# A change to a kernel

A Trainium2 kernel in Tile for eight cores. Each change is traced through the code before it is run; then its result is given, and at the end why.

## The inputs

From the reference program:

~~~python
D_MODEL = 1024
BATCH = 1
SEQ = 512
DEPTH = 2
GRID_W = 64
CTX_LEN = 256
N_MIXERS = 3
N_MOD = 9
D_FF = 2816
MACARON_W = 0.5
NORM_EPS = 1e-6
NEG_INF = -1e9
DA_HEADS = 8
DA_HEAD_DIM = 64
DA_Q_BLOCK = 128
ROPE_BASE = 10000.0
ROPE_PAIRS = DA_HEAD_DIM // 4
NA_HEADS = 16
NA_HEAD_DIM = D_MODEL // NA_HEADS
NA_ROWS = 8
NA_COLS = 16
RW_HEAD = 64
RW_HEADS = D_MODEL // RW_HEAD
RW_DECAY_LORA = 64
RW_AAA_LORA = 64
RW_GATE_LORA = 160
RW_LN_EPS = 64e-5
kernel_name = 'hybrid_diffattn_natten_rwkv7_dit'
_drawn_inputs = setup_float32
def setup_float32(seed: int = 0) -> dict:
    key = jax.random.key(0)
    ks = iter(jax.random.split(key, 48))
    f32 = jnp.float32
    D, F = D_MODEL, D_FF
    n_a, n_b, n_c = [len(range(m, DEPTH, N_MIXERS)) for m in range(N_MIXERS)]
    def nrm(shape, scale):
        return jax.random.normal(next(ks), shape, f32) * scale
    def gain(shape):
        return 1.0 + nrm(shape, 0.05)
    return {
        'x': nrm((BATCH, SEQ, D), 1.0),
        'c': nrm((BATCH, D), 1.0),
        'ctx': nrm((BATCH, CTX_LEN, D), 1.0),
        'c_ctx': nrm((D,), 1.0),
        'ada_w': nrm((DEPTH, D, N_MOD * D), 0.5 * D ** -0.5),
        'ada_b': nrm((DEPTH, N_MOD * D), 0.02),
        'norm_g': gain((DEPTH, 6, D)),
        'ffn_w_in': nrm((DEPTH, 2, D, 2 * F), D ** -0.5),
        'ffn_w_out': nrm((DEPTH, 2, F, D), F ** -0.5),
        'da_w_in': nrm((n_a, D, 3 * D), D ** -0.5),
        'da_w_out': nrm((n_a, D, D), D ** -0.5),
        'da_lambda': nrm((n_a, 4, DA_HEAD_DIM), 0.1),
        'da_subln_g': gain((n_a, 2 * DA_HEAD_DIM)),
        'na_w_in': nrm((n_b, D, 3 * D), D ** -0.5),
        'na_w_out': nrm((n_b, D, D), D ** -0.5),
        'na_rpb': nrm((n_b, NA_HEADS, 2 * NA_ROWS - 1, 2 * NA_COLS - 1), 0.2),
        'rw_mu': jax.random.uniform(next(ks), (n_c, 6, D), f32),
        'rw_w_in': nrm((n_c, D, 3 * D), D ** -0.5),
        'rw_w_out': nrm((n_c, D, D), D ** -0.5),
        'rw_w0': jax.random.uniform(next(ks), (n_c, 2, D), f32, -6.0, -1.0),
        'rw_w1': nrm((n_c, 2, D, RW_DECAY_LORA), D ** -0.5),
        'rw_w2': nrm((n_c, 2, RW_DECAY_LORA, D), 0.1 * RW_DECAY_LORA ** -0.5),
        'rw_a0': nrm((n_c, 2, D), 0.1),
        'rw_a1': nrm((n_c, 2, D, RW_AAA_LORA), D ** -0.5),
        'rw_a2': nrm((n_c, 2, RW_AAA_LORA, D), RW_AAA_LORA ** -0.5),
        'rw_g1': nrm((n_c, D, RW_GATE_LORA), D ** -0.5),
        'rw_g2': nrm((n_c, RW_GATE_LORA, D), RW_GATE_LORA ** -0.5),
        'rw_k_k': 0.85 + nrm((n_c, D), 0.05),
        'rw_k_a': gain((n_c, D)),
        'rw_r_k': nrm((n_c, RW_HEADS, RW_HEAD), 0.1),
        'rw_ln_g': gain((n_c, D)),
        'rw_ln_b': nrm((n_c, D), 0.02),
    }
def setup_float32(seed=0):
    import zlib
    import numpy as np
    out = dict(_drawn_inputs(seed))
    spreads = {}
    factors = {'da_subln_g': 3.453, 'na_rpb': 5.283}
    for name, (base, spread) in spreads.items():
        noise = np.random.default_rng([zlib.crc32(name.encode()), seed]).standard_normal(out[name].shape)
        drawn = base * np.exp(spread * noise) if base else spread * noise
        out[name] = __import__('jax').numpy.asarray(drawn.astype(out[name].dtype))
    for name, factor in factors.items():
        out[name] = (out[name] * factor).astype(out[name].dtype)
    return out
def setup_inputs():
    return {k: jnp.asarray(v).astype(jnp.bfloat16) for k, v in setup_float32(0).items()}
~~~

## The kernel

This version passes the check below. Parts that the changes do not touch are left out, as marked.

~~~python
import math
import numpy as np
import ml_dtypes
import concourse.bass as bass
from concourse import mybir
FP = mybir.dt.float32
BF = mybir.dt.bfloat16
ACT = mybir.ActivationFunctionType
ALU = mybir.AluOpType
AX = mybir.AxisListType
GROUPS = [list(range(8))]
EPS = 1e-6
FSH = 352
FCH = [(0, 128), (128, 128), (256, 96)]
LAM_INIT = 0.8 - 0.6 * math.exp(0.0)
WIN0 = [0, 8, 24, 32]
def input_shard_spec():
    ax = ("core_a", "core_b", "hbm")
    return {"x": (None, ax, None), "ctx": (None, ax, None)}
def _bf(a):
    return np.ascontiguousarray(a.astype(np.float32)).astype(ml_dtypes.bfloat16)
def _rope_tables():
    t = np.arange(512)
    pos = np.stack([t // 64, t % 64], axis=0).astype(np.float32)
    freq = (10000.0 ** (-np.arange(16, dtype=np.float32) / 16)).astype(np.float32)
    cos = np.zeros((128, 512), np.float32)
    sin = np.zeros((128, 512), np.float32)
    for p in range(128):
        axis, pair = (p % 64) // 32, p % 16
        ang = pos[axis] * freq[pair]
        cos[p], sin[p] = np.cos(ang), np.sin(ang)
    return cos, sin
def _perm():
    m = np.zeros((128, 128), np.float32)
    for d in range(128):
        if (d % 32) < 16:
            m[d + 16, d] = -1.0
        else:
            m[d - 16, d] = 1.0
    return m
def _window_onehot():
    w = np.zeros((32, 64, 32), np.float32)
    for c in range(64):
        start = min(max(c - 8, 0), 48)
        for k in range(32):
            kc = WIN0[c // 16] + k
            if start <= kc < start + 16:
                w[kc - c + 15, c, k] = 1.0
            else:
                w[31, c, k] = -1e9
    return w.reshape(32, 2048)
class Kern:
    def __init__(self, tc, ins, outs):
        self.tc, self.nc, self.ins, self.out = tc, tc.nc, ins, outs[0]
    def exchange(self, out, in_, stream, **pat):
        with self.tc.collective(replica_groups=GROUPS, shared_outs=[out], sems=1, stream=stream) as cc:
            inc = cc.remote_dma_broadcast_einops(out, in_, remote_sem=cc.sems[0], **pat)
            cc.wait_inc(cc.sems[0], inc, acquire=[out])
    def plan_loads(self):
        self.flight, self.window, self.limit, self.per = [], False, 620000, 1
        self.todo, self.have, self.gate, self.slots, self.tag_of, self.stop = [], {}, None, {}, {}, ("ada", "s", 0)
        self.plan_ada("p", 0, 0, 384)
        self.plan_win(0, 0)
        self.plan_wout(0, 0)
        self.plan_ada("q", 0, 3072, 384)
        self.plan_qkv("da", 0)
        self.plan_ada("s", 0, 6144, 384)
        self.plan_wo("da", 0)
        self.plan_win(0, 1)
        self.plan_wout(0, 1)
        self.plan_ada("r", 1, 0, 1152)
        self.plan_win(1, 0)
        self.plan_wout(1, 0)
        self.plan_qkv("na", 1)
        self.plan_wo("na", 1)
        self.plan_win(1, 1)
        self.plan_wout(1, 1)
    def plan(self, key, shape, tag, bufs, pieces):
        self.slots.setdefault(tag, bufs)
        def first():
            self.slots[tag] -= 1
            self.tag_of[key] = tag
            self.have[key] = self.wp.tile(shape, BF, name=tag, tag=tag, bufs=bufs)
        for i, f in enumerate(pieces):
            self.todo.append((key, tag, first if i == 0 else None, f))
    def after_gate(self, d):
        if self.gate is not None:
            self.tc.add_manual_dep(d.ins, self.gate.ins.name, mybir.DependencyInfo(mybir.DependencyClass.Sync, mybir.DependencyReason.DATA), reason="paced load")
    def pop(self, i=0):
        key, tag, first, f = self.todo.pop(i)
        if first:
            first()
        o, src = f(self.have[key])
        d = self.nc.sync.dma_start(out=o, in_=src)
        self.after_gate(d)
        size = math.prod(o.shape)
        if self.window:
            left = self.limit - size
            for f, n in reversed(self.flight):
                left -= n
                if left < 0:
                    self.tc.add_manual_dep(d.ins, f.ins.name, mybir.DependencyInfo(mybir.DependencyClass.Sync, mybir.DependencyReason.DATA), reason="loads in flight")
                    break
        self.flight.append((d, size))
    def tick(self, inst, n=1):
        n *= self.per
        self.gate = inst
        for _ in range(n):
            seen = set()
            for i, (key, tag, first, f) in enumerate(self.todo):
                if key == self.stop:
                    return
                if key not in seen and (first is None or (self.slots[tag] > 0 and tag not in seen)):
                    self.pop(i)
                    break
                seen |= {key, tag}
            else:
                return
    def done(self, *keys):
        for k in keys:
            self.slots[self.tag_of[k]] += 1
    def need(self, *keys):
        while True:
            i = next((i for i, t in enumerate(self.todo) if t[0] in keys), None)
            if i is None:
                break
            self.pop(i)
        r = [self.have[k] for k in keys]
        return r if len(r) > 1 else r[0]
    def plan_win(self, l, i):
        src = self.ins["ffn_w_in"][l, i].rearrange("(k p) f -> p k f", p=128)
        pc = []
        d = 4 - 2 * l
        for k in range(0, 8, d):
            for s in range(2):
                pc.append(lambda t, s=s, k=k: (t[:, k : k + d, s, :], src[:, k : k + d, bass.ds(self.pid * FSH + s * 2816, FSH)]))
        self.plan(("win", l, i), [128, 8, 2, FSH], "win", 2, pc)
    def plan_wout(self, l, i):
        src = self.ins["ffn_w_out"][l, i].rearrange("(r j) d -> j r d", j=FSH)
        for c, (o, n) in enumerate(FCH):
            k = 2 - l
            self.plan(("wout", l, i, c), [128, 8, 1024], "wout", 5, [
                lambda t, h=h, o=o, n=n: (t[0:n, h : h + k, :], src[o : o + n, h : h + k, :]) for h in range(0, 8, k)])
    def plan_qkv(self, name, l):
        src = self.ins[name + "_w_in"][0].rearrange("(k p) f -> p k f", p=128)
        self.plan(("wqkv", l), [128, 8, 3, 128], "wqkv", 1, [
            lambda t, s=s: (t[:, :, s, :], src[:, :, bass.ds(self.pid * 128 + s * 1024, 128)]) for s in range(3)])
    def plan_wo(self, name, l):
        srco = self.ins[name + "_w_out"][0].rearrange("(r p) d -> p r d", p=128)
        k = 2 - l
        self.plan(("wo", l), [128, 8, 1024], "wout", 5, [
            lambda t, h=h: (t[:, h : h + k, :], srco[:, h : h + k, :]) for h in range(0, 8, k)])
    def plan_ada(self, tag, l, off, per):
        src = self.ins["ada_w"][l].rearrange("(k p) f -> p k f", p=128)
        for j in range(0, per, 384):
            self.plan(("ada", tag, j // 384), [128, 8, 384], "ada", 3, [
                lambda t, j=j, k=k: (t[:, k : k + 4, :], src[:, k : k + 4, bass.ds(self.pid * per + off + j, 384)]) for k in (0, 4)])
    def ada_part(self, nw, tag, j, bias, M, between=None):
        nc = self.nc
        w = self.need(("ada", tag, j))
        n = 3 * nw
        ps = self.ps.tile([128, 16, 2], FP, name="adaps", tag="st")
        for i in range(3):
            for k in range(8):
                o = 128 * i
                nc.tensor.matmul(ps[:, i, :], w[:, k, o : o + 128], self.cT[:, k, :], start=(k == 0), stop=(k == 7))
        if j == 0:
            self.mine = self.cp.tile([128, n, 2], FP, name="adam" + tag)
        mine = self.mine
        with self.tc.high_priority():
            mi = nc.vector.tensor_copy(mine[:, 3 * j : 3 * j + 3, :], ps[:, 0:3, :])
        self.done(("ada", tag, j))
        if j < nw - 1:
            return
        every = self.cp.tile([128, 8, n, 2], FP, name="adae" + tag)
        self.exchange(every[:], mine[:], "m", repeat="R p n t -> S p R n t")
        if between:
            between(mi)
        with self.tc.high_priority():
            nc.vector.tensor_tensor(
                out=M, in0=every[:].rearrange("p r n t -> p (r n) t"),
                in1=bias.unsqueeze(2).to_broadcast([128, 8 * n, 2]), op=ALU.add)
    def derive(self, l, s, coef):
        nc, M, g = self.nc, self.M[l], self.gT
        A = self.cp.tile([128, 8, 2], FP, name=f"A{l}{s}")
        G = self.cp.tile([128, 8, 2], FP, name=f"G{l}{s}")
        m = lambda j: M[:, 8 * j : 8 * j + 8, :]
        gb = lambda j: g[:, 6 * l + j, :].unsqueeze(2).to_broadcast([128, 8, 2])
        nc.vector.scalar_tensor_tensor(out=A[:], in0=m(3 * s + 1), scalar=1.0, in1=gb(2 * s), op0=ALU.add, op1=ALU.mult)
        nc.vector.scalar_tensor_tensor(out=G[:], in0=m(3 * s + 2), scalar=coef, in1=gb(2 * s + 1), op0=ALU.mult, op1=ALU.mult)
        return A, m(3 * s), G
    def rsqrt(self, out, ms, scale, tag):
        n = ms.shape[-1]
        l = self.sp.tile([128, n], FP, name="lnm", tag="lnm" + tag)
        self.nc.scalar.activation(out=l[:], in_=ms, func=ACT.Ln, scale=scale, bias=self.eps[:])
        return self.nc.scalar.activation(out=out, in_=l[:], func=ACT.Exp, scale=-0.5)
    def rstd(self, sq, n, tag, ss=None):
        nc = self.nc
        if ss is None:
            ss = self.ps.tile([128, 512], FP, name="ss", tag="st")[:]
        for k in range(8):
            nc.tensor.matmul(ss[:, 0:n], self.ones1024[:], sq[:, k, :], start=(k == 0), stop=(k == 7))
        r = self.sp.tile([128, n], BF, name="rstd", tag="rstd" + tag)
        self.rsqrt(r[:], ss[:, 0:n], 1.0, tag)
        return r[:].unsqueeze(1).to_broadcast([128, 4, n])
    def bc(self, v, t, n):
        return v[:, :, t : t + 1].to_broadcast([128, v.shape[1], n])
    def square(self, st, src):
        sq = self.sp.tile([128, 8, st["n"]], BF, name="sq", tag="sq" + st["name"], bufs=1)
        self.nc.scalar.activation(out=sq[:, 0:4, :], in_=src[:, 0:4, :], func=ACT.Square)
        self.nc.scalar.activation(out=sq[:, 4:8, :], in_=src[:, 4:8, :], func=ACT.Square)
        return sq
    def start(self, st, s, late=False, ss=None):
# ... lines 214 to 218 left out
        with self.tc.high_priority():
            sq = self.square(st, h)
            ha = h
            eng = st.get("eng") or nc.vector
            if not late:
                ha = self.sp.tile([128, 8, n], BF, name="ha", tag="ha" + nm)
                eng.tensor_tensor(out=ha[:], in0=h[:], in1=self.bc(self.mods[s][0], t, n), op=ALU.mult)
            rb = self.rstd(sq, n, nm, ss)
            u = self.sp.tile([128, 8, n], BF, name="u", tag="u" + nm, bufs=1)
            st["ug"] = []
            step = 8 // nx
            for i in range(nx):
                for k in range(i * step, i * step + step, 4):
                    q = slice(k, k + 4)
                    prev = ui if k else None
                    ui = eng.tensor_tensor(out=u[:, q, :], in0=ha[:, q, :], in1=rb, op=ALU.mult)
                    if prev is not None:
                        self.order(prev, ui)
                    if not late:
                        ui = eng.tensor_tensor(out=u[:, q, :], in0=u[:, q, :], in1=st["B"][s][:, q, :], op=ALU.add)
                if nm == "c":
                    if i == 0:
                        both = self.xp.tile([128, nx, 8, step, n], BF, name="ug", tag="ugc")
                    ug = both[:, i]
                else:
                    ug = self.xp.tile([128, 8, step, n], BF, name="ug", tag=f"ug{nm}{i}")[:]
                self.exchange(ug, u[:, i * step : i * step + step, :], "m" if nm == "c" and i else nm + str(i), repeat="R p k f -> S p R k f")
                st["ug"].append(ug)
        st["u_i"] = ui
    def modulate(self, st, s, after=None, lo=0, hi=8):
        A, B, _ = self.mods[s]
        t = st["t"]
        with self.tc.high_priority():
            for k in range(lo, hi):
                v = self.ug(st, k)
                i = self.nc.vector.tensor_scalar(out=v, in0=v, scalar1=A[:, k, t : t + 1], scalar2=B[:, k, t : t + 1], op0=ALU.mult, op1=ALU.add)
                if after is not None:
                    self.order(after, i)
                after = i
        return i
    def ug(self, st, k):
        step = 8 // len(st["ug"])
        return st["ug"][k // step][:, :, k % step, :]
    def post(self, st, y, G, out=None, after=None):
        nc, h, n, t = self.nc, st["h"], st["n"], st["t"]
        nm = st["name"]
        with self.tc.high_priority():
            sq = self.square(st, y)
            yg = self.sp.tile([128, 8, n], BF, name="yg", tag="ha" + nm)
# ... lines 268 to 271 left out
            o = h if out is None else out
            eng = st.get("eng") or nc.vector
            for k in (0, 4):
                q = slice(k, k + 4)
                i = eng.tensor_tensor(out=yg[:, q, :], in0=yg[:, q, :], in1=rb, op=ALU.mult)
                if k:
                    self.order(ai, i)
                ai = eng.tensor_tensor(out=o[:, q, :], in0=h[:, q, :], in1=yg[:, q, :], op=ALU.add)
    def prep(self, s, sts):
        with self.tc.high_priority():
            self.mods[s] = self.derive(s[0], s[1], 1.0 if s[1] == 1 else 0.5)
            for st in sts:
                n, t, nm = st["n"], st["t"], st["name"]
                bx = self.sp.tile([128, 8, n], BF, name="Bx", tag="Bx" + nm)
                self.nc.gpsimd.tensor_copy(bx[:], self.bc(self.mods[s][1], t, n))
                st["B"][s] = bx
    def mm1(self, st, w, lo=0, hi=3, hooks={}, ticks=(1,) * 6):
        nc, n, nm = self.nc, st["n"], st["name"]
        N = 8 * n
# ... lines 291 to 293 left out
        for c in range(lo, hi):
            o, m = FCH[c]
            pss = [self.half(), self.half()]
            split = c == 0 and (len(st["ug"]) == 2 or st["s"] == (0, 0))
            if split:
                for s in range(2):
                    for k in range(4):
                        nc.tensor.matmul(pss[s][0:m, 0:N], w[:, k, s, o : o + m], self.ug(st, k), start=(k == 0), stop=False)
            for s in range(2):
# ... lines 303 to 305 left out
                if s == 0:
                    e = self.sp.tile([128, N], FP, name="sg", tag="sg" + nm)
# ... lines 308 to 312 left out
                if s == 0:
                    self.tick(mm, ticks[2 * c])
                    if 2 * c in hooks:
                        hooks[2 * c]()
            with self.tc.high_priority():
                st["hm_i"] = nc.vector.tensor_tensor(
                    out=hm[c // 2][0:m, :, c % 2, :], in0=ps[0:m, 0:N].rearrange("p (r f) -> p r f", r=8),
                    in1=e[0:m, :].rearrange("p (r f) -> p r f", r=8), op=ALU.mult)
            if c:
# ... lines 322 to 324 left out
                else:
                    g = self.xp.tile([128, 8, 3 - c, n], BF, name="hg", tag=f"hg{nm}{c}")
                    out = g[:]
                self.exchange(out, hm[c // 2][:], nm + str(c - 1), rearrange="R p S c f -> S p R c f")
                st["hg"][c // 2] = g
            self.tick(mm, ticks[2 * c + 1])
            if 2 * c + 1 in hooks:
                hooks[2 * c + 1]()
    def mm2_last(self, st, wk, hg, done):
        nc = self.nc
        w = self.need(*[wk + (c,) for c in range(3)])
        for a in range(2):
            y = self.ps.tile([128, 4, 64], FP, name="y", tag="y")
# ... lines 338 to 347 left out
    def mm2(self, st, wk, lo=0, hi=24, hooks={}, ticks=(), last=None):
        nc, n = self.nc, st["n"]
        if lo == 0:
            st["y"] = self.ps.tile([128, 8, 64], FP, name="y", tag="y")
# ... lines 352 to 367 left out
    def half(self):
        return self.pb.tile([128, 512], FP, name="half", tag="half", bufs=4, offset=0)
    def big(self, dims=(2, 512)):
        return self.pb.tile([128, *dims], FP, name="big", tag="big", bufs=2, offset=0)
    def order(self, first, then):
        self.tc.add_manual_dep(then.ins, first.ins.name, mybir.DependencyInfo(mybir.DependencyClass.NoSync, mybir.DependencyReason.DATA), reason="order")
    def warm(self, n, ps=None):
        if ps is None:
            ps = self.half()
        elif isinstance(ps, str):
            ps = self.ps.tile([128, 512], FP, name="warm", tag=ps)
        for i in range(n):
            self.nc.tensor.matmul(ps[:].rearrange("p (a b) -> p a b", a=4), self.ones1024[:], self.ones1024[:].unsqueeze(1).to_broadcast([128, 4, 128]), start=True, stop=True)
    def new_y(self):
        return self.ps.tile([128, 8, 64], FP, name="y", tag="y")
    def proj_T(self, ps, w, s, st, ticks=0):
        for k in range(8):
            mm = self.nc.tensor.matmul(ps, w[:, k, s, :], self.ug(st, k), start=(k == 0), stop=(k == 7))
        self.tick(mm, ticks)
    def proj_part(self, ps, w, s, st, a):
        for k in range(a, a + 4):
            self.nc.tensor.matmul(ps[:], w[:, k, s, :], self.ug(st, k), start=(k == 0), stop=(k == 7))
    def proj_KQ(self, pk, pq, w, st, between=None, mid=None):
        for a in (0, 4):
            if a and mid:
                mid()
            for s, ps in ((1, pk), (0, pq)):
                for k in range(a, a + 4):
                    self.nc.tensor.matmul(ps[:], w[:, k, s, :], self.ug(st, k), start=(k == 0), stop=(k == 7))
                if between and a and s:
                    between()
    def proj_V(self, V, slot, w, st):
        nc, n = self.nc, st["n"]
        g = 128 // n
        nch = 8 // g
        ps = self.ps.tile([128, 4, 128], FP, name="vps", tag="y")
        for i in range(nch):
            for k in range(8):
                for q in range(g):
                    nc.tensor.matmul(ps[n * q : n * q + n, i, :], self.ug(st, k)[:, g * i + q, :], w[:, k, 2, :], start=(k == 0), stop=(k == 7))
        nc.scalar.copy(out=V[:, slot : slot + nch, :], in_=ps[:, 0:nch, :])
    def window_V(self, V, slot, w, st):
        nc = self.nc
        ps = self.ps.tile([128, 512], FP, name="vT", tag="y")
        self.proj_T(ps[:], w, 2, st)
        vw = self.ap.tile([128, 4, 8, 32], BF, name="vw", tag="vw")
        src = ps[:].rearrange("p (r c) -> p r c", r=8)
        def copies():
            for b in (0, 2):
                o = ps[:, WIN0[b] : WIN0[b] + 32]
                two = bass.AP(o.tensor, o.offset, [list(o.ap[0]), [8, 2], [64, 8], [1, 32]])
                (nc.vector.tensor_copy if b else nc.scalar.copy)(out=vw[:, b : b + 2], in_=two)
        def turn():
            pt = self.ps.tile([128, 8, 128], BF, name="vt", tag="st")
            flat = vw[:].rearrange("p b r c -> p (b r c)")
            for j in range(8):
                nc.tensor.transpose(pt[:, j, :], flat[:, 128 * j : 128 * j + 128], self.ident[:])
            self.order(self.last_max, nc.vector.tensor_copy(V[:, slot : slot + 8, :], pt[:]))
        return copies, turn
    def out_proj(self, st, og, wo, y):
        nc, n = self.nc, st["n"]
        for r in range(8):
            for d in range(8):
                nc.tensor.matmul(y[:, d, 0:n], wo[:, r, 128 * d : 128 * d + 128], og[:, r, :],
                                 start=(r == 0 and d == 0), stop=(r == 7 and d == 7))
        return y[:, :, 0:n]
    def rope(self, ps, scale, dst, between=None):
        nc = self.nc
        raw = self.sp.tile([128, 512], BF, name="raw", tag="raw")
# ... lines 437 to 441 left out
        t1 = self.sp.tile([128, 512], BF, name="t1", tag="t1", bufs=1)
        nc.vector.tensor_tensor(out=t1[:], in0=raw[:], in1=self.cos[:], op=ALU.mult)
        t2 = self.sp.tile([128, 512], BF, name="t2", tag="sgx")
        nc.vector.tensor_tensor(out=t2[:], in0=rot[:], in1=self.sin[:], op=ALU.mult)
        nc.vector.tensor_tensor(out=dst, in0=t1[:], in1=t2[:], op=ALU.add)
    def softmax(self, S, nk, j, nm, sm, max=True):
        nc = self.nc
# ... lines 449 to 457 left out
        p = self.sp.tile([128, 768], BF, name="p", tag=f"p{j}")
        nc.scalar.activation(out=p[:, 0:nk], in_=S, func=ACT.Exp, bias=nm[:, j : j + 1], scale=1.0, accum_out=sm[:, j : j + 1])
        return p
    def diag(self, sm, j, ident, after=None):
        nc = self.nc
        c = self.sp.tile([128, 1], FP, name="cs", tag=f"cs{j}")
        i = nc.vector.reciprocal(out=c[:], in_=sm[:, j : j + 1])
        if after is not None:
            self.order(after, i)
        d = self.sp.tile([128, 128], BF, name="dg", tag=f"dg{j}")
        i = nc.vector.tensor_scalar(out=d[:], in0=ident[:], scalar1=c[:], scalar2=None, op0=ALU.mult)
        self.diags[j] = i
        return d, i
    def flush(self):
        if self.pending:
            f, self.pending = self.pending, None
            f()
    def diag_pair(self, sm, idents):
        ds = [self.diag(sm, 0, idents[0]), None]
        def second():
            ds[1] = self.diag(sm, 1, idents[1], self.last_max)
        self.pending = second
        return ds
    def da_scores(self, qT, qo, kT, nk, ticks, mid=None):
        nc = self.nc
        ps_ = []
        sm = self.sp.tile([128, 2], FP, name="sm", tag="sm")
        nm = self.sp.tile([128, 2], FP, name="nmax", tag="nmax")
        if nk <= 256:
            S = self.big()
# ... lines 488 to 492 left out
        else:
            for j in range(2):
                S = self.big((1024,))
# ... lines 496 to 500 left out
                for a in range(0, nk, 512):
                    b = min(a + 512, nk)
                    mm = nc.tensor.matmul(S[:, a:b], qT[lo, qo : qo + 128], kT[lo, a:b], start=True, stop=True)
                ps_.append(self.softmax(S[:, 0:nk], nk, j, nm, sm))
                if j == 0:
                    self.flush()
# ... lines 507 to 510 left out
    def da_turn(self, pd, nch):
# ... lines 512 to 514 left out
        pts = self.sp.tile([128, 8, 128], BF, name="pts", tag="pts")
        for a in range(0, nch, 3):
            b = min(a + 3, nch)
            pt = self.ps.tile([128, 4, 128], FP, name="pt", tag="st")
# ... lines 519 to 526 left out
    def da_values(self, pts, V, nch, O, oo):
        nc = self.nc
        for c in range(nch):
            nc.tensor.matmul(O[:, oo : oo + 128], pts[:, c, :], V[:, c, :], start=(c == 0), stop=(c == nch - 1))
    def pipeline(self, scores, n, turn, values, hooks={}, between=()):
        self.diags, self.last_max, self.pending = [None, None], None, None
        pcs = [scores(0)]
        for f in between[:1]:
            f()
        pcs.append(scores(1))
        for f in between[1:]:
            f()
        for t in range(n):
            pts = turn(pcs[t])
            if t + 2 < n:
                pcs.append(scores(t + 2))
            if t in hooks:
                hooks[t]()
            values(t, pts)
    def da_norm(self, st, Os):
        nc, n, nm = self.nc, st["n"], st["name"]
        nt = 8 * n // 128
        ob = self.sp.tile([128, nt, 128], BF, name="obn", tag="obn" + nm, bufs=1)
        for i, O in enumerate(Os):
            ss = self.sp.tile([128, 2], FP, name="oss", tag="oss")
            for t in range(2):
                sq = self.sp.tile([128, 128], BF, name="osq", tag="osq")
                nc.scalar.activation(out=sq[:], in_=O[:, 128 * t : 128 * t + 128], func=ACT.Square, accum_out=ss[:, t : t + 1])
            r = self.sp.tile([128, 2], FP, name="orstd", tag="orstd")
            self.rsqrt(r[:], ss[:], 1.0 / 128, "o")
            for t in range(2):
                nc.vector.tensor_scalar(out=ob[:, 2 * i + t, :], in0=O[:, 128 * t : 128 * t + 128], scalar1=r[:, t : t + 1], scalar2=None, op0=ALU.mult)
        return ob
    def da_send(self, st, ob):
        nc, n, nm = self.nc, st["n"], st["name"]
        nt = 8 * n // 128
        pt = self.ps.tile([128, 4, 128], BF, name="opt", tag="st")
        for t in range(nt):
            nc.tensor.transpose(pt[:, t, :], ob[:, t, :], self.ident[:])
        om = self.sp.tile([128, 8, n], BF, name="om", tag="om" + nm, bufs=1)
        nc.vector.tensor_scalar(out=om[:].rearrange("p r f -> p (r f)"), in0=pt[:, 0:nt, :].rearrange("p t q -> p (t q)"), scalar1=self.subg[:], scalar2=None, op0=ALU.mult)
        return self.gather_o(st, om, "1" if nm == "x" else "0")
    def gather_o(self, st, om, stream="0"):
        n, nm = st["n"], st["name"]
        og = self.xp.tile([128, 8, n], BF, name="og", tag="og" + nm)
        self.exchange(og[:], om[:], nm + stream, rearrange="R p S f -> S p R f")
        return og
    def diff_attention(self, sc, sx, s, bT):
        nc = self.nc
        G = self.mods[s][2]
        nxt = (0, 2)
        w = self.need(("wqkv", 0))
        kT = self.ap.tile([128, 768], BF, name="kT", tag="kT")
        qTc = self.ap.tile([128, 256], BF, name="qTc", tag="qTc")
        qTx = self.ap.tile([128, 512], BF, name="qTx", tag="qTx")
        V = self.ap.tile([128, 10, 128], BF, name="V", tag="V")
# ... lines 583 to 591 left out
        def ada_s():
            self.ada_part(1, "s", 0, bT[:, 0, 48:72], self.M[0][:, 48:72, :])
            self.prep(nxt, [sc, sx])
            self.warm(4, wt)
        Oc = [self.ps.tile([128, 512], FP, name="O", tag="y")]
        wt = self.ps.tile([128, 512], FP, name="warm", tag="y")
        kq, og = [], []
        def values_c(t, p):
            kq.append(self.half())
            self.proj_part(kq[t], w, 1 - t, sx, 0)
            self.da_values(p, V, 2, Oc[0], 128 * t)
# ... lines 603 to 606 left out
        self.proj_part(pq, w, 0, sx, 4)
        og.append(self.da_send(sc, obc))
        ogc = og[0]
        self.rope(pk[:], 1.0, kT[:, 256:768])
# ... lines 611 to 613 left out
        wo = self.need(("wo", 0))
        sc["eng"] = nc.gpsimd
        def out_c():
            ys.append(self.new_y())
            ys.append(self.out_proj(sc, ogc, wo, ys[0]))
            self.warm(2, "st")
        def start_c():
            self.start(sc, nxt, ss=ys[0][:].rearrange("p a b -> p (a b)"))
        def post_c():
            self.post(sc, ys[1], G, after=self.first_max)
            self.warm(2, "st")
        Ox, ys = [], []
        self.stop = ("win", 1, 0)
        def start_x():
            self.start(sx, nxt)
            self.stop, self.limit = None, 400000
            self.tick(sx["u_i"], 8)
            self.per = 2
        def values(t, p):
            if t % 2 == 0:
                Ox.append(self.ps.tile([128, 512], FP, name="O", tag="y"))
            self.da_values(p, V, 6, Ox[-1], 128 * (t % 2))
        self.pipeline(lambda t: self.da_scores(qTx, 128 * t, kT, 768, (6, 6, 6, 6)[t], start_c if t == 3 else None), 4, lambda pd: self.da_turn(pd, 6), values,
                      between=(out_c, post_c))
        sc["eng"] = None
        w_in = self.need(("win", 0, 1))
        obx = self.da_norm(sx, Ox)
        og = []
        self.mm1(sc, w_in, 0, 2, {2: lambda: og.append(self.da_send(sx, obx))})
        self.mm1(sc, w_in, 2, 3)
        yx = self.out_proj(sx, og[0], wo, self.new_y())
# ... lines 645 to 648 left out
    def na_scores(self, b, qT, kT):
# ... lines 650 to 652 left out
        S = [self.half(), self.half()]
# ... lines 654 to 661 left out
        nm = self.sp.tile([128, 2], FP, name="nmax", tag="nmax")
        sm = self.sp.tile([128, 2], FP, name="sm", tag="sm")
        p = [self.softmax(S[0][:], 512, 0, nm, sm)]
        self.flush()
        p.append(self.softmax(S[1][:], 512, 1, nm, sm))
        return p, self.diag_pair(sm, (self.ident, self.ident))
    def na_turn(self, pd, b):
# ... lines 669 to 671 left out
        pts = self.sp.tile([128, 8, 128], BF, name="pts", tag="pts")
        for h in range(2):
            if h and b % 2 == 0:
                self.warm(2, "y")
            pt = self.ps.tile([128, 4, 128], FP, name="pt", tag="st")
# ... lines 677 to 683 left out
    def na_values(self, b, pts, V, O):
        nc = self.nc
        for c in range(4):
            slot = c if c < 2 else 2 * b + c
            for h in range(2):
                lo = slice(64 * h, 64 * h + 64)
                nc.tensor.matmul(O[lo, 128 * (b % 2) : 128 * (b % 2) + 128], V[:, slot, 64 * h : 64 * h + 64], pts[:, 4 * h + c, :], start=(c == 0), stop=(c == 3))
    def na_attention(self, sc, sx, s, halves):
        nc = self.nc
        w = self.need(("wqkv", 1))
        kT = self.ap.tile([128, 768], BF, name="kT", tag="kT")
        qT = self.ap.tile([128, 4, 8, 16], BF, name="qT", tag="qTx")
        V = self.ap.tile([128, 10, 128], BF, name="V", tag="V")
# ... lines 697 to 708 left out
        G = self.mods[s][2]
        wo = self.need(("wo", 1))
        og, ys, Os = [], [], []
        def send(i):
            om = self.sp.tile([128, 8, 32], BF, name="om", tag="om" + halves[i]["name"], bufs=1)
            with self.tc.high_priority():
                nc.vector.tensor_copy(om[:].rearrange("p r (b c) -> p b r c", b=2), Os[i][:, 0:256].rearrange("p (b r c) -> p b r c", b=2, r=8))
            og.append(self.gather_o(halves[i], om))
        for b in range(4):
            pts = self.na_turn(pcs[b], b)
            if b < 2:
                pcs.append(self.na_scores(b + 2, qT, kT))
            if b == 0:
                self.proj_V(V, 0, w, sc)
                self.done(("wqkv", 1))
                vturn()
            if b % 2 == 0:
                Os.append(self.ps.tile([128, 512], FP, name="O", tag="y"))
# ... lines 727 to 731 left out
            if b == 2:
                ys.append(self.out_proj(halves[0], og[0], wo, self.new_y()))
        self.warm(4)
        self.start(halves[0], (1, 2))
        ys.append(self.out_proj(halves[1], og[1], wo, self.new_y()))
        self.done(("wo", 1))
        self.warm(2)
        self.post(halves[1], ys[1], G)
        self.warm(3)
    def na_loads(self):
        nc, pid = self.nc, self.pid
        rp = self.cp.tile([32, 32], BF, name="rp")
        nc.vector.memset(rp[:], 1.0)
        self.after_gate(nc.sync.dma_start(out=rp[0:30, 0:31], in_=self.ins["na_rpb"][0].rearrange("h a b -> (h a) b")[bass.ds(pid * 30, 30), :]))
        oh = self.wp.tile([32, 2048], BF, name="oh", tag="ada", bufs=3)
        nc.sync.dma_start(out=oh[:], in_=nc.inline_tensor(_bf(_window_onehot()), name="window_onehot")[:])
        return rp, oh
    def na_bias_table(self, rp, oh):
        nc = self.nc
        pt = self.ps.tile([32, 32], BF, name="rpt", tag="st")
        nc.tensor.transpose(pt[:], rp[:], self.ident[0:32, 0:32])
        rpT = self.cp.tile([32, 32], BF, name="rpT")
        nc.vector.tensor_copy(rpT[:], pt[:])
        return rpT, oh
    def na_bias(self, rpT, oh):
        nc = self.nc
        tt = self.wp.tile([32, 2048], BF, name="tt", tag="ada", bufs=3)
# ... lines 759 to 763 left out
        T = self.dp.tile([2, 64, 15, 32], BF, name="T")
        for h in range(2):
            nc.sync.dma_start(out=T[h].rearrange("c a k -> a c k"), in_=tt[15 * h : 15 * h + 15, :].rearrange("a (c k) -> a c k", c=64))
        self.bias = self.cp.tile([128, 4, 2, 256], BF, name="bias")
        for r in range(8):
            for h in range(2):
                nc.sync.dma_start(
                    out=self.bias[16 * r : 16 * r + 16, :, h, :],
                    in_=T[h].rearrange("(b c) a k -> c b (a k)", b=4)[:, :, 32 * (7 - r) : 32 * (15 - r)])
    def da_consts(self):
        nc, ins, cp = self.nc, self.ins, self.cp
        self.perm = cp.tile([128, 128], BF, name="perm")
        self.after_gate(nc.sync.dma_start(out=self.perm[:], in_=nc.inline_tensor(_bf(_perm()), name="rope_perm")[:]))
        cos, sin = _rope_tables()
        self.cos = cp.tile([128, 512], BF, name="cos")
        self.after_gate(nc.sync.dma_start(out=self.cos[:], in_=nc.inline_tensor(_bf(cos), name="rope_cos")[:]))
        self.sin = cp.tile([128, 512], BF, name="sin")
        self.after_gate(nc.sync.dma_start(out=self.sin[:], in_=nc.inline_tensor(_bf(sin), name="rope_sin")[:]))
        lv = cp.tile([128, 4, 64], BF, name="lv")
        self.after_gate(nc.sync.dma_start(out=lv[:], in_=ins["da_lambda"][0].partition_broadcast(128)))
        sg = cp.tile([128, 1], BF, name="sg")
        self.after_gate(nc.sync.dma_start(out=sg[:], in_=ins["da_subln_g"][0].rearrange("(p o) -> p o", o=1)))
        return lv, sg
    def da_lam(self, lv, sg):
        nc, cp = self.nc, self.cp
        self.subg = cp.tile([128, 1], FP, name="subg")
        nc.vector.tensor_scalar(out=self.subg[:], in0=sg[:], scalar1=1.0 - LAM_INIT, scalar2=None, op0=ALU.mult)
        lp = cp.tile([128, 2, 64], FP, name="lp")
        nc.vector.tensor_tensor(out=lp[:], in0=lv[:, 0:4:2, :], in1=lv[:, 1:4:2, :], op=ALU.mult)
        ls = cp.tile([128, 2], FP, name="ls")
        nc.vector.tensor_reduce(out=ls[:], in_=lp[:], axis=AX.X, op=ALU.add)
        le = cp.tile([128, 2], FP, name="le")
        nc.scalar.activation(out=le[:], in_=ls[:], func=ACT.Exp)
        lam = cp.tile([128, 1], FP, name="lam")
        nc.vector.scalar_tensor_tensor(out=lam[:], in0=le[:, 0:1], scalar=LAM_INIT, in1=le[:, 1:2], op0=ALU.add, op1=ALU.subtract)
        self.nident = cp.tile([128, 128], BF, name="nident")
        nc.vector.tensor_scalar(out=self.nident[:], in0=self.ident[:], scalar1=lam[:], scalar2=-1.0, op0=ALU.mult, op1=ALU.mult)
    def run(self):
        tc, nc, ins = self.tc, self.nc, self.ins
        MS = bass.MemoryType
        import contextlib
        with contextlib.ExitStack() as es:
            pool = lambda name, bufs, **k: es.enter_context(tc.tile_pool(name=name, bufs=bufs, **k))
            self.cp = pool("const", 1)
            self.wp = pool("w", 1)
            self.xp = pool("x", 1)
            self.sp = pool("s", 2)
            self.ap = pool("a", 1)
            self.ps = pool("ps", 2, space=MS.PSUM)
            self.pb = pool("pb", 2, space=MS.PSUM)
            self.dp = pool("d", 1, space=MS.DRAM)
            with tc.manual_schedule(engines={mybir.EngineType.PE}):
                self.body()
    def body(self):
        tc, nc, ins, cp = self.tc, self.nc, self.ins, self.cp
        self.pid = pid = nc.partition_id()
        nc.scalar.preload_act_table_set("natural_log_exp_and_others")
        self.ident = cp.tile([128, 128], BF, name="ident")
        nc.sync.dma_start(out=self.ident[:], in_=nc.inline_tensor(_bf(np.eye(128)), name="identity")[:])
        crow = cp.tile([16, 128], BF, name="crow")
        nc.sync.dma_start(out=crow[0:8, :], in_=ins["c"][0].rearrange("(k p) -> k p", p=128))
        nc.sync.dma_start(out=crow[8:16, :], in_=ins["c_ctx"].rearrange("(k p) -> k p", p=128))
        cr = self.wp.tile([32, 1024], BF, name="cr", tag="ada", bufs=3)
        nc.scalar.dma_start(out=cr[:], in_=ins["ctx"][0])
        xr = self.wp.tile([64, 1024], BF, name="xr", tag="ada", bufs=3)
        nc.scalar.dma_start(out=xr[:], in_=ins["x"][0])
        self.plan_loads()
        self.need(("ada", "p", 0))
        self.pop()
        self.pop()
        grow = cp.tile([96, 128], BF, name="grow")
        nc.scalar.dma_start(out=grow[:], in_=ins["norm_g"].rearrange("l j (k p) -> (l j k) p", p=128))
        brow = cp.tile([72, 2, 128], BF, name="brow")
        nc.scalar.dma_start(out=brow[:], in_=ins["ada_b"].rearrange("l (m p) -> m l p", p=128))
        self.ones1024 = cp.tile([128, 128], BF, name="ones1024")
        nc.vector.memset(self.ones1024[:], 1.0 / 1024)
        self.eps = cp.tile([128, 1], FP, name="eps")
        nc.vector.memset(self.eps[:], EPS)
        self.hm = {}
        for nm, n in (("c", 32), ("x", 64)):
            self.hm[nm] = []
            for i in range(2):
                t = cp.tile([128, 8, 2 - i, n], BF, name=f"hm{nm}{i}")
                if i:
                    nc.gpsimd.memset(t[96:128], 0.0)
                self.hm[nm].append(t)
        sc = {"name": "c", "n": 32, "t": 1, "s": None, "B": {}, "last": False}
        sx = {"name": "x", "n": 64, "t": 0, "s": None, "B": {}, "last": True}
        self.mods = {}
        def gains(mi):
# ... lines 854 to 857 left out
            self.gT = cp.tile([128, 12, 8], FP, name="gT")
            pt = self.ps.tile([128, 96], BF, name="gps", tag="st")
            nc.tensor.transpose(pt[:], grow[:], self.ident[0:96, 0:96])
            nc.vector.tensor_copy(self.gT[:].rearrange("p j k -> p (j k)"), pt[:])
            for l in range(2):
                pt = self.ps.tile([128, 72], BF, name="bps", tag="st")
                nc.tensor.transpose(pt[:], brow[:, l, :], self.ident[0:72, 0:72])
                nc.vector.tensor_copy(bT[:, l, :], pt[:])
        def rows(st, row):
            n = st["n"]
            pt = self.ps.tile([128, 8, 64], BF, name="hps", tag="st")
            for k in range(8):
                nc.tensor.transpose(pt[:, k, 0:n], row[:, 128 * k : 128 * k + 128], self.ident[0:n, 0:n])
            st["h"] = self.sp.tile([128, 8, n], FP, name="h", tag="h" + st["name"], bufs=1)
            nc.vector.tensor_copy(st["h"][:], pt[:, :, 0:n])
        rows(sc, cr)
        rows(sx, xr)
        crs = cp.tile([16, 128], BF, name="crs")
        ce = cp.tile([16, 128], FP, name="ce")
        nc.scalar.activation(out=ce[:], in_=crow[:], func=ACT.Exp, scale=-1.0)
        nc.scalar.activation(out=ce[:], in_=ce[:], func=ACT.Ln, bias=1.0)
        nc.scalar.activation(out=ce[:], in_=ce[:], func=ACT.Exp, scale=-1.0)
        nc.vector.tensor_tensor(out=crs[:], in0=ce[:], in1=crow[:], op=ALU.mult)
        pt = self.ps.tile([128, 16], BF, name="cps", tag="st")
        nc.tensor.transpose(pt[:], crs[:], self.ident[0:16, 0:16])
        self.cT = cp.tile([128, 8, 2], BF, name="cT")
        nc.vector.tensor_copy(self.cT[:].rearrange("p k t -> p t k"), pt[:].rearrange("p (t k) -> p t k", t=2))
        self.start(sc, (0, 0), late=True)
        self.warm(2)
        self.M = [cp.tile([128, 72, 2], FP, name=f"M{l}") for l in range(2)]
        bT = cp.tile([128, 2, 72], FP, name="bT")
        self.ada_part(1, "p", 0, bT[:, 0, 0:24], self.M[0][:, 0:24, :], gains)
        self.mods[(0, 0)] = self.derive(0, 0, 0.5)
        mi = self.modulate(sx, (0, 0), self.modulate(sc, (0, 0), sx["u_i"]), 0, 4)
        self.warm(5)
        s = (0, 0)
        w = self.need(("win", 0, 0))
        wk = ("wout", 0, 0)
        G = self.mods[s][2]
        self.mm1(sc, w, 0, 3, {1: lambda: self.modulate(sx, s, sc["hm_i"], 4, 8)}, ticks=(0, 1, 0, 1, 0, 1))
        self.mm1(sx, w)
        self.done(("win", 0, 0))
        def ada_q():
            self.ada_part(1, "q", 0, bT[:, 0, 24:48], self.M[0][:, 24:48, :])
            self.prep((0, 1), [sc, sx])
        def next_c():
            self.start(sc, (0, 1))
            self.stop = None
            self.gate = sc["u_i"]
            self.lam_in = self.da_consts()
            self.tick(sc["u_i"], 6)
        yc = self.mm2(sc, wk)
        yx = self.mm2(sx, wk, 0, 24, {3: lambda: self.post(sc, yc, G), 7: ada_q, 13: next_c})
        self.warm(2)
        self.post(sx, yx, G, after=sc["u_i"])
        self.warm(4)
        self.diff_attention(sc, sx, (0, 1), bT)
        s = (0, 2)
        def ada_r(j):
            self.ada_part(3, "r", j, bT[:, 1, :], self.M[1][:])
        na_in = []
        def loads():
            na_in.extend(self.na_loads())
            self.prep((1, 0), [sc, sx])
        ada_r(0)
        self.warm(2)
        ada_r(1)
        self.warm(2)
        w = self.need(("win", 0, 1))
        G = self.mods[s][2]
        self.mm1(sx, w, 0, 3, {0: lambda: self.post(sc, sc["y"][:, :, 0:32], G), 1: lambda: ada_r(2), 2: loads, 4: lambda: self.start(sc, (1, 0))}, ticks=(2, 2, 2, 1, 1, 1))
        self.done(("win", 0, 1))
        yx = self.mm2(sx, ("wout", 0, 1), ticks=(7, 11, 15, 19))
        s = (1, 0)
        w = self.need(("win", 1, 0))
        wk = ("wout", 1, 0)
        G1 = self.mods[s][2]
        self.mm1(sc, w, 0, 3, {0: lambda: self.post(sx, yx, G), 3: lambda: self.start(sx, (1, 0))}, ticks=(0,) * 6)
        self.prep((1, 1), [sc, sx])
        self.mm2(sc, wk, 0, 8, ticks=(7,), last=False)
        bias = []
        self.mm1(sx, w, 0, 3, {3: lambda: bias.extend(self.na_bias_table(*na_in))})
        self.done(("win", 1, 0))
        yx = self.mm2(sx, wk, 0, 8, ticks=(3,), last=False)
        self.done(wk + (0,))
        yx = self.mm2(sx, wk, 8, 24, {9: lambda: self.na_bias(*bias)}, ticks=(11, 15), last=False)
        yc = self.mm2(sc, wk, 8, 24, {11: lambda: self.post(sx, yx, G1), 22: lambda: self.start(sx, (1, 1))}, last=True)
        self.warm(2, "y")
        self.post(sc, yc, G1, after=sx["u_i"])
        self.warm(8, "y")
        self.prep((1, 2), [sx])
        s = (1, 2)
        joint = [self.xp.tile([128, 8, 2, 2 - i, 32], BF, name="hgj", tag=f"hgx{i + 1}") for i in range(2)]
        halves = []
        for i, nm in enumerate(("c", "x")):
            lo = slice(32 * i, 32 * i + 32)
            hm = [t[:].rearrange("p s c f -> p (s c f)")[:, 0 : 256 * (2 - j)].rearrange("p (s c f) -> p s c f", s=8, c=2 - j) for j, t in enumerate(self.hm[nm])]
            halves.append({"name": nm, "n": 32, "t": 0, "s": None, "last": True, "hm": hm, "joint": (joint, i),
                           "h": sx["h"][:, :, lo], "B": {s: sx["B"][s][:, :, lo]}})
        self.na_attention(sc, sx, (1, 1), halves)
        w = self.need(("win", 1, 1))
        self.mm1(halves[0], w, 0, 3, {0: lambda: self.start(halves[1], s)})
        hT = []
        def turn_h():
            hb = self.sp.tile([128, 8, 64], BF, name="hb", tag="raw")
            nc.vector.tensor_copy(hb[:], sx["h"][:])
            pt = self.ps.tile([64, 8, 128], BF, name="hTp", tag="st")
            for k in range(8):
                nc.tensor.transpose(pt[:, k, :], hb[:, k, :], self.ident[:])
            t = self.ap.tile([64, 1024], BF, name="hT", tag="vw")
            nc.scalar.copy(out=t[:], in_=pt[:].rearrange("p k f -> p (k f)"))
            hT.append(t)
        self.mm1(halves[1], w, 0, 3, {5: turn_h})
        G, hT = self.mods[s][2], hT[0]
        dst = self.out[0].rearrange("(r t) f -> t r f", r=8)
        ss = self.pb.tile([64, 512], FP, name="ss", tag="half", bufs=4, offset=0)
        ops, sqs, ygs = [], [], []
        def piece(i, y):
            with tc.high_priority():
                q = slice(4 * i, 4 * i + 4)
                sq = self.sp.tile([128, 4, 64], BF, name="sq", tag="sqx", bufs=1) if i == 0 else self.sp.tile([128, 4, 64], BF, name="sq2", tag="sqc", bufs=1)
                nc.scalar.activation(out=sq[:], in_=y, func=ACT.Square)
                yg = self.sp.tile([128, 4, 64], BF, name="yg", tag="hax")
                nc.vector.tensor_tensor(out=yg[:], in0=y, in1=self.bc(G[:, q, :], 0, 64), op=ALU.mult)
            sqs.append(sq)
            ygs.append(yg)
        def sums(i):
            for k in range(4):
                nc.tensor.matmul(ss[:, 0:1], sqs[i][:, k, :], self.ones1024[:, 0:1], start=(i == 0 and k == 0), stop=(i == 1 and k == 3))
        def turn(i):
            pt = self.ps.tile([64, 4, 128], BF, name="ops", tag="st")
            for k in range(4):
                nc.tensor.transpose(pt[:, k, :], ygs[i][:, k, :], self.ident[:])
            ops.append(pt)
        self.mm2_last(sx, ("wout", 1, 1), joint, {"y": piece, 16: lambda: (sums(0), turn(0))})
        sums(1)
        turn(1)
        with tc.high_priority():
            r = cp.tile([64, 1], FP, name="rT")
            l = cp.tile([64, 1], FP, name="lT")
            nc.scalar.activation(out=l[:], in_=ss[:, 0:1], func=ACT.Ln, bias=self.eps[0:64, :])
            nc.scalar.activation(out=r[:], in_=l[:], func=ACT.Exp, scale=-0.5)
            for i, eng in ((0, nc.sync), (1, nc.scalar)):
                q = slice(512 * i, 512 * i + 512)
                ob = self.sp.tile([64, 512], BF, name="ob", tag="pts")
                nc.vector.scalar_tensor_tensor(out=ob[:], in0=ops[i][:].rearrange("p k f -> p (k f)"), scalar=r[:], in1=hT[:, q], op0=ALU.mult, op1=ALU.add)
                oe = self.wp.tile([64, 8, 512], BF, name="oe", tag="win", bufs=2)
                self.exchange(oe[:], ob[:], f"x{i}", repeat="R p f -> S p R f")
                eng.dma_start(out=dst[:, :, q], in_=oe[:])
def kernel(tc, ins, outs):
    Kern(tc, ins, outs).run()
~~~

## The check

Each version is built for the chip and then run in the instruction-level simulator with its race detector on. The run must end, and the outputs must be finite and agree with the reference within bounds. A version can fail by a data race, a semaphore race, a deadlock, NaN or inf, wrong values, a read of memory that it has not written, or a refusal by the build. The simulator fills memory that was never written with NaN and refuses most reads of bytes that still belong to an earlier tile. Tile gives a tile its slot at its first write; tiles of one tag take their slots in the order in which the code first writes them, while other ready work may be reordered; a deadlock over slots is found when the kernel is built.

## Change 1, to the kernel above

~~~diff
--- before.py
+++ after.py
@@ -2,6 +2,7 @@
 import numpy as np
 import ml_dtypes
 import concourse.bass as bass
+from concourse.replica_groups import PhysicalAddress, get_dma_mask_from_physical, logical_to_physical_core_id
 from concourse import mybir
 FP = mybir.dt.float32
 BF = mybir.dt.bfloat16
@@ -56,6 +57,19 @@
         with self.tc.collective(replica_groups=GROUPS, shared_outs=[out], sems=1, stream=stream) as cc:
             inc = cc.remote_dma_broadcast_einops(out, in_, remote_sem=cc.sems[0], **pat)
             cc.wait_inc(cc.sems[0], inc, acquire=[out])
+    def gather_first(self, outs, ins):
+        tc = self.tc
+        with tc.collective(replica_groups=GROUPS, shared_outs=[o[:] for o in outs], sems=len(outs), stream="x0") as cc:
+            for arm in tc.SwitchCoreId([mybir.EngineType.Pool], n=128):
+                rank = arm.logical % 8
+                chip = [logical_to_physical_core_id(arm.logical - rank + r, 0, trn_type="TRN2") for r in range(8)]
+                masks = [get_dma_mask_from_physical(p, chip[0]) for p in chip]
+                to = PhysicalAddress.from_phys(chip[0])
+                for o, i, sem in zip(outs, ins, cc.sems):
+                    cc.remote_dma(o[:, rank, :], i[:], remote_sem=sem, pid=to.pnc, routing_id=to.rid, dma_engine_mask=masks[rank])
+                if rank == 0:
+                    for o, sem in zip(outs, cc.sems):
+                        cc.wait_inc(sem, sum(bin(m).count("1") for m in masks), acquire=[o[:]])
     def plan_loads(self):
         self.flight, self.window, self.limit, self.per = [], False, 620000, 1
         self.todo, self.have, self.gate, self.slots, self.tag_of, self.stop = [], {}, None, {}, {}, ("ada", "s", 0)
@@ -997,12 +1011,15 @@
             l = cp.tile([64, 1], FP, name="lT")
             nc.scalar.activation(out=l[:], in_=ss[:, 0:1], func=ACT.Ln, bias=self.eps[0:64, :])
             nc.scalar.activation(out=r[:], in_=l[:], func=ACT.Exp, scale=-0.5)
-            for i, eng in ((0, nc.sync), (1, nc.scalar)):
+            obs, oes = [], []
+            for i in range(2):
                 q = slice(512 * i, 512 * i + 512)
                 ob = self.sp.tile([64, 512], BF, name="ob", tag="pts")
                 nc.vector.scalar_tensor_tensor(out=ob[:], in0=ops[i][:].rearrange("p k f -> p (k f)"), scalar=r[:], in1=hT[:, q], op0=ALU.mult, op1=ALU.add)
-                oe = self.wp.tile([64, 8, 512], BF, name="oe", tag="win", bufs=2)
-                self.exchange(oe[:], ob[:], f"x{i}", repeat="R p f -> S p R f")
-                eng.dma_start(out=dst[:, :, q], in_=oe[:])
+                obs.append(ob)
+                oes.append(self.wp.tile([64, 8, 512], BF, name="oe", tag="win", bufs=2))
+            self.gather_first(oes, obs)
+            for i, eng in ((0, nc.sync), (1, nc.scalar)):
+                eng.dma_start(out=dst[:, :, 512 * i : 512 * i + 512], in_=oes[i][:])
 def kernel(tc, ins, outs):
     Kern(tc, ins, outs).run()
~~~

### Trace

1. Diff, hunk by hunk.
- Import: adds `PhysicalAddress`, `get_dma_mask_from_physical`, `logical_to_physical_core_id`.
- `gather_first`: one collective on stream `"x0"`, `sems=len(outs)` = 2, shared outs the two `oe` tiles. A switch over 128 core ids on Pool sends `ins` to `o[:, rank, :]` of one destination; a wait appears under `if rank == 0`.
- Tail of `body`: two `ob` (tag `pts`) and two `oe` (tag `win`, `bufs=2`) are named first, then one `gather_first`, then two output DMAs from sync and scalar. The per-half `exchange` calls on `x0` and `x1` are gone.

2. Shapes. `ob` is [64, 512] BF, 1024 bytes per partition; `o[:, rank, :]` of a [64, 8, 512] tile is [64, 512]. For rank 0 that is columns 0..511 of the flat row, for rank 3 columns 1536..2047, for rank 7 columns 3584..4095. All lie inside the 8192 bytes of `oe`. The output view `(r t) f -> t r f` with r=8 gives [64, 8, 512] for each `q`. The old pattern `R p f -> S p R f` put sender R in the same place, so the layout at the destination is unchanged. The widths agree.

3. Slots of `pts` and `win`. Pool `sp` has two buffers, so `obs[0]` and `obs[1]` are live together in two `pts` slots, whose earlier readers (`na_values`) come far ahead of this tail. `oe` takes 8192 bytes where a `win` tile has 8*2*352*2 = 11264, so the tag does not grow. The tag's weight tiles are (0,0), (0,1), (1,0), (1,1), in two slots; then come the two `oe`. Their predecessors are (1,0) and (1,1), last read by `mm1(halves[1], w, 0, 3, ...)`, ahead of `mm2_last`. No cyclic wait over slots is visible: neither `ob` needs a later tile.

4. Which core receives? In an arm, `rank = arm.logical % 8`, and `chip` holds the eight physical ids from `arm.logical - rank` up. For logical 0: rank 0, base 0. For logical 3: rank 3, base 0. For logical 7: rank 7, base 0. `to = PhysicalAddress.from_phys(chip[0])` is therefore core 0 of the group in every arm. The inner loop over `zip(outs, ins, cc.sems)` makes two sends per core, both to `chip[0]`. There is no loop over destinations. So core 0 receives 16 pieces, and cores 1 to 7 receive none.

5. Could the semaphore totals on core 0 disagree? Sender r uses `masks[r]`, which was computed from `p = chip[r]` towards `chip[0]`. Sends for half i go to `cc.sems[i]`. The wait is for `sum(bin(m).count("1") for m in masks)`, the engine counts of all eight senders added up, once per half. If each participating engine posts one increment, the full sum is needed, so no early subset meets it. The Trainium skill's page on DMA bandwidth and descriptors says that only the full completion count means all the data landed, and warns of several DMAs sharing one semaphore; here the wait is for the last of all counts, so an early completion of one sender cannot stand in for another. Each half has its own semaphore. How `remote_dma` counts its mask is builder code and is not printed; nothing shown contradicts the sum.

6. Could Pool on core 0 stall on its own sends? In the arm, the two `remote_dma` lines come before the two `wait_inc` lines, and every other core sends without a `wait_inc` in its arm. The sends of ranks 1 to 7 do not depend on rank 0's wait. No cycle appears from the printed lines. Readiness of core 0's `oe` for remote writes is declared through `shared_outs`, as in `exchange`; the handshake itself is not printed.

7. What orders the output DMA on core 0? `cc.wait_inc(sem, ..., acquire=[o[:]])` acquires both tiles, and `eng.dma_start(out=dst..., in_=oes[i][:])` follows the collective. With full counts, each `oe` on core 0 holds all eight row blocks: 8*64 = 512 rows and two halves of 512 columns, which is the whole result. Core 0's data is right.

8. What do cores 1 to 7 read? The last loop, `for i, eng in ((0, nc.sync), (1, nc.scalar)): eng.dma_start(out=dst[:, :, 512 * i : 512 * i + 512], in_=oes[i][:])`, stands outside the switch, so every core runs it. On core 3 the question is who wrote `oes[0]`. Candidates are the local engines (none name `oe`), its own `remote_dma` (destination `chip[0]`, not itself), and its peers (step 4: all send to `chip[0]`). Its own piece is not put into its own `oe` either. No writer exists. The old line `self.exchange(oe[:], ob[:], ...)` broadcast to all S, which is what filled the tile on each core; that write went away with it.

9. What lies in those bytes? On cores 1 to 7 they were last written by the loads of `win` tiles (1,0) and (1,1). So the bytes are finite weights and not the NaN fill, provided the slot was covered: 8192 of 11264 bytes on partitions 0..63, all loaded by `plan_win`. But the read goes through tile `oe`, while the bytes still belong to the earlier `win` tile. By the check's terms that read is refused. Were it let through, these cores would store weights to their output, which would be wrong values if that core's output is compared. NaN is not met first.

10. Remaining places. The 64-partition operands start at partition 0. The scalar queue's output DMA follows the `Exp` on the same engine and depends on the collective, not on that queue's order. The 128 arms add Pool control flow; its cost is no matter of correctness. Whether the imported helpers accept these arguments cannot be told from printed lines. The hidden parts (`mm2_last`, `mm1` and the others) are untouched.

11. Weighing. Core 0's path closes on counts, layout and acquire. On seven of the eight cores the final DMA certainly reads `oe` bytes nobody wrote, on every schedule, since no arm sends to them and the store is unconditional. The forecast is a refused read of memory still owned by the earlier `win` tile. Wrong values on those cores rank second. A pass remains possible only if the check neither polices nor compares the other cores' stores.

Verdict before the run: it reads memory that it has not written, or goes out of bounds (chance of passing: 27 in 100).

### Result

The version read memory that it had not written, or went out of bounds.

~~~text
concourse.bass_interp.WorkerFailure: Worker process crashed during simulation: 2 (exit code 1), 3 (exit code 1), 4 (exit code 1), 7 (exit code 1), 8 (exit code 1)
Worker 2 raised RuntimeError: Attempt to read data for sbuf tensor oe_4417 (id: 390) accessed memory that's potentially conflicting with
- win_2094 (line 97, id: 223)
~~~

## Why change 1 failed

Another version passed the same check. Against the failing version:

~~~diff
--- before.py
+++ after.py
@@ -57,10 +57,10 @@
         with self.tc.collective(replica_groups=GROUPS, shared_outs=[out], sems=1, stream=stream) as cc:
             inc = cc.remote_dma_broadcast_einops(out, in_, remote_sem=cc.sems[0], **pat)
             cc.wait_inc(cc.sems[0], inc, acquire=[out])
-    def gather_first(self, outs, ins):
+    def gather_first(self, outs, ins, dst):
         tc = self.tc
         with tc.collective(replica_groups=GROUPS, shared_outs=[o[:] for o in outs], sems=len(outs), stream="x0") as cc:
-            for arm in tc.SwitchCoreId([mybir.EngineType.Pool], n=128):
+            for arm in tc.SwitchCoreId([mybir.EngineType.Pool, mybir.EngineType.SP], n=128):
                 rank = arm.logical % 8
                 chip = [logical_to_physical_core_id(arm.logical - rank + r, 0, trn_type="TRN2") for r in range(8)]
                 masks = [get_dma_mask_from_physical(p, chip[0]) for p in chip]
@@ -70,6 +70,8 @@
                 if rank == 0:
                     for o, sem in zip(outs, cc.sems):
                         cc.wait_inc(sem, sum(bin(m).count("1") for m in masks), acquire=[o[:]])
+                    for k, o in enumerate(outs):
+                        self.nc.sync.dma_start(out=dst[:, :, 512 * k : 512 * k + 512], in_=o[:])
     def plan_loads(self):
         self.flight, self.window, self.limit, self.per = [], False, 620000, 1
         self.todo, self.have, self.gate, self.slots, self.tag_of, self.stop = [], {}, None, {}, {}, ("ada", "s", 0)
@@ -1018,8 +1020,6 @@
                 nc.vector.scalar_tensor_tensor(out=ob[:], in0=ops[i][:].rearrange("p k f -> p (k f)"), scalar=r[:], in1=hT[:, q], op0=ALU.mult, op1=ALU.add)
                 obs.append(ob)
                 oes.append(self.wp.tile([64, 8, 512], BF, name="oe", tag="win", bufs=2))
-            self.gather_first(oes, obs)
-            for i, eng in ((0, nc.sync), (1, nc.scalar)):
-                eng.dma_start(out=dst[:, :, 512 * i : 512 * i + 512], in_=oes[i][:])
+            self.gather_first(oes, obs, dst)
 def kernel(tc, ins, outs):
     Kern(tc, ins, outs).run()
~~~

In `gather_first` every arm sets `to = PhysicalAddress.from_phys(chip[0])`, so all eight cores push their two pieces to one core only: 16 pieces arrive there and none on the other seven. The loop after `self.gather_first(oes, obs)` is outside the switch, so all eight cores run `eng.dma_start(out=dst[:, :, 512 * i : 512 * i + 512], in_=oes[i][:])`.

Only the `rank == 0` arm announces a count. After the join a dependent waits for the largest count, but the join pads the other arms up to it, so that wait is met on ranks 1 to 7 with nothing written. `oe` has tag `win`, so its bytes there still belong to a weight tile: the message's `oe_4417` against `win_2094`. Which half `oe_4417` is, the message does not say.

The deciding rule comes from the message and the stated check: most reads of bytes still owned by an earlier tile are refused, this store's read of `oe` among them. The removed `exchange` had pushed to every core.

The repair moves the stores under `if rank == 0` (SP joins the switch for them) and deletes the common loop. That cures the read. Ranks 1 to 7 then store nothing through these lines.

On a chip, ranks 1 to 7 would store stale weights (not run). Whether that harms depends on whether anything uses their output, which the printed code does not show.

The trace in hindsight. Step 8 decided it, with step 4's single destination and step 9's old owner; the message names the same pair of tiles, an `oe` and a `win`.

Step 3 is false in "(1,0) and (1,1), last read by `mm1(halves[1], w, 0, 3, ...)`": that holds for (1,1) only; (1,0) is last passed to `self.mm1(sx, w, 0, 3, {3: ...})` before `done(("win", 1, 0))`.

Step 6 treats "rank 0's wait" as something Pool performs; by default `wait_inc` executes nothing itself and holds back later uses of the acquired buffers.

Step 9 rightly has the read refused; step 11's remaining doubt, whether the check polices the other cores' stores, is settled by the message. The join's padding, which lets ranks 1 to 7 through, was not traced. Step 10's helper arguments are accepted, since workers reached simulation.

To carry over. When a broadcast becomes a gather to one core, list who writes the destination tile on each other core, and check that every reader of it after the switch runs only where data arrives; a count announced in one arm does not give the other arms the data.
